# A change to a kernel

A Trainium2 kernel in Tile for eight cores. Each change is traced through the code before it is run; then its result is given, and at the end why.

## The inputs

From the reference program:

~~~python
D_MODEL = 1024
BATCH = 1
SEQ = 256
DEPTH = 1
A_HEADS = 8
A_HEAD_DIM = 64
A_WIDTH = A_HEADS * A_HEAD_DIM
MOBA_BLOCK = 256
MOBA_TOPK = 3
MOBA_QCHUNK = 128
M_HEADS = 4
M_HEAD_DIM = 128
M_WIDTH = M_HEADS * M_HEAD_DIM
M_CONV = 4
M_CHUNK = 64
N_EXPERTS = 32
TOP_K = 4
D_FF = 1024
SWIGLU_LIMIT = 7.0
SWIGLU_ALPHA = 1.702
MOE_BLOCK = 256
ROPE_THETA = 10000.0
EPS = 1e-6
NEG = -1e30
IN_SIZES = (A_WIDTH, A_WIDTH, A_WIDTH, M_WIDTH, M_WIDTH, M_WIDTH, M_WIDTH, M_HEADS, M_HEADS, D_MODEL, D_MODEL)
IN_SPLITS = tuple(sum(IN_SIZES[:i + 1]) for i in range(len(IN_SIZES) - 1))
IN_COLS = sum(IN_SIZES)
kernel_name = 'hybrid_moba_mlstm_moe_block'
_drawn_inputs = setup_float32
def setup_float32(seed: int = 0) -> dict:
    key = jax.random.key(0)
    ks = jax.random.split(key, 18)
    f32 = jnp.float32
    L = DEPTH
    def nrm(k, shape, scale):
        return jax.random.normal(k, shape, f32) * scale
    return {
        'x': nrm(ks[0], (BATCH, SEQ, D_MODEL), 1.0),
        'norm_mix_w': 1.0 + nrm(ks[1], (L, D_MODEL), 0.02),
        'w_in': nrm(ks[2], (L, D_MODEL, IN_COLS), D_MODEL ** -0.5),
        'm_conv_w': nrm(ks[3], (L, M_CONV, 2 * M_WIDTH), M_CONV ** -0.5),
        'm_conv_b': nrm(ks[4], (L, 2 * M_WIDTH), 0.01),
        'm_gate_bias': jnp.concatenate([nrm(ks[5], (L, M_HEADS), 0.1),
                                        3.0 + 3.0 * jax.random.uniform(ks[6], (L, M_HEADS), f32)], axis=-1),
        'm_head_norm_w': 1.0 + nrm(ks[7], (L, M_WIDTH), 0.02),
        'w_branch': nrm(ks[8], (L, A_WIDTH + M_WIDTH, D_MODEL), A_WIDTH ** -0.5),
        'w_out': nrm(ks[9], (L, D_MODEL, D_MODEL), D_MODEL ** -0.5),
        'norm_ffn_w': 1.0 + nrm(ks[10], (L, D_MODEL), 0.02),
        'w_router': nrm(ks[11], (L, D_MODEL, N_EXPERTS), D_MODEL ** -0.5),
        'b_router': nrm(ks[12], (L, N_EXPERTS), 0.01),
        'w_mlp1': nrm(ks[13], (L, N_EXPERTS, D_MODEL, 2 * D_FF), D_MODEL ** -0.5),
        'b_mlp1': nrm(ks[14], (L, N_EXPERTS, 2 * D_FF), 0.01),
        'w_mlp2': nrm(ks[15], (L, N_EXPERTS, D_FF, D_MODEL), D_FF ** -0.5),
        'b_mlp2': nrm(ks[16], (L, N_EXPERTS, D_MODEL), 0.01),
        'norm_final_w': 1.0 + nrm(ks[17], (D_MODEL,), 0.02),
    }
def setup_float32(seed=0):
    import zlib
    import numpy as np
    out = dict(_drawn_inputs(seed))
    spreads = {}
    factors = {'m_conv_b': 3.531,
     'm_head_norm_w': 2.82,
     'b_mlp1': 8.0,
     'b_mlp2': 8.0,
     'norm_final_w': 2.869}
    for name, (base, spread) in spreads.items():
        noise = np.random.default_rng([zlib.crc32(name.encode()), seed]).standard_normal(out[name].shape)
        drawn = base * np.exp(spread * noise) if base else spread * noise
        out[name] = __import__('jax').numpy.asarray(drawn.astype(out[name].dtype))
    for name, factor in factors.items():
        out[name] = (out[name] * factor).astype(out[name].dtype)
    return out
def setup_inputs():
    return {k: jnp.asarray(v).astype(jnp.bfloat16) for k, v in setup_float32(0).items()}
~~~

## The kernel

This version passes the check below. Lines that stand in the diff are not repeated here, as marked.

~~~python
import math
import numpy as np
import concourse.bass as bass
from concourse import mybir
AXES = ("core_a", "core_b", "hbm")
GROUPS = [list(range(8))]
F32, BF, F16 = mybir.dt.float32, mybir.dt.bfloat16, mybir.dt.float16
I32, U32 = mybir.dt.int32, mybir.dt.uint32
ALU = mybir.AluOpType
ACT = mybir.ActivationFunctionType
# ... lines 11 to 16 stand in the diff
        "w_out": (None, None, AXES),
        "w_router": (None, AXES, None),
        "w_mlp1": (None, AXES, None, None),
        "b_mlp1": (None, AXES, None),
        "w_mlp2": (None, AXES, None, None),
        "b_mlp2": (None, AXES, None),
    }
def _tables():
    c16 = np.zeros((128, 128 * 3 + 64 + 64), np.float16)
    r = np.arange(128)
    c16[:, 0:128] = np.eye(128)
    c16[:, 128:256] = r[None, :] > r[:, None]
    c16[:, 256:384] = r[None, :] < r[:, None]
    for m in range(64):
        c16[(m + 32) % 64, 384 + m] = 1.0
# ... lines 32 to 38 stand in the diff
    cs[0:32, 256:512] = -sin
    cs[32:64, 256:512] = sin
    return c16, cs
def kernel(tc, ins, outs):
    nc = tc.nc
    V, S, G, T = nc.vector, nc.scalar, nc.gpsimd, nc.tensor
    x_d = ins["x"]
    w_in = ins["w_in"]
    w1_d, w2_d = ins["w_mlp1"], ins["w_mlp2"]
    c16_np, cs_np = _tables()
    c16_d = nc.inline_tensor(c16_np, name="c16tab")
    cs_d = nc.inline_tensor(cs_np, name="ropetab")
    S.preload_act_table_set("natural_log_exp_and_others")
# ... lines 52 to 58 stand in the diff
    pp = tc.alloc_tile_pool(name="ps", bufs=8, space=bass.MemoryType.PSUM)
    mp = tc.alloc_tile_pool(name="mix", bufs=1)
    mx_pool = tc.alloc_tile_pool(name="mixa", bufs=1)
    def bank(name, dt=F32, parts=128):
        n = 512 if dt == F32 else 1024
        return pp.tile([128, n], dt, name=name, tag="b")
# ... lines 65 to 139 stand in the diff
    for e, i in order[:NB]:
        wch[e, i] = load_c(e, i, wp)
    id16 = c16[:, 0:128]
    su = c16[:, 128:256]
# ... lines 144 to 154 stand in the diff
    epsc = cp.tile([128, 1], F32, name="epsc")
    V.memset(epsc[:], EPS)
    iota = c16[:, 448:512]
    def rsq(out, in_, scale):
# ... lines 159 to 178 stand in the diff
    rr = mp.tile([128, 2], F32, name="rr")
    S.activation(junk[:], x_sb[:, 0, :], ACT.Square, accum_out=ss[:, 0:1])
# ... lines 181 to 195 stand in the diff
        for k in range(8):
            T.matmul(out, lhsT=lhs(k), rhs=xnT[:, k, :], start=start and k == 0, stop=stop and k == 7, **kw)
    gp = bank("gp")
    for j, c in ((0, 897), (1, 896)):
        o = gp[:, j * 256:(j + 1) * 256]
        T.matmul(o, lhsT=gb[0:1, 1 - j:2 - j].to_broadcast([1, 128]), rhs=ones[0:1, :], start=True, stop=False)
        proj(o, lambda k: win[:, k, c:c + 1].to_broadcast([128, 128]), start=False)
    mqk = bank("mqk")
    for j in range(2):
        proj(mqk[:, j * 256:(j + 1) * 256], lambda k: win[:, k, 384 + 128 * j:512 + 128 * j])
    qk = bank("qk")
    for j in range(2):
        proj(qk[0:64, j * 256:(j + 1) * 256], lambda k: win[:, k, 64 * j:64 * j + 64])
    vp = bank("vp")
# ... lines 210 to 215 stand in the diff
    fa, fm = mt("fa"), mt("fm")
    fe = fl = fa
    S.activation(fa[:], fz, ACT.Abs)
    S.activation(fe[:], fa[:], ACT.Exp, scale=-1.0)
    S.activation(fl[:], fe[:], ACT.Ln, bias=one32[:])
    V.tensor_scalar(fm[:], fz, 0.0, None, ALU.min)
    bc, ac, mc = mt("bc"), mt("ac"), mt("mc")
    V.tensor_tensor_scan(bc[:], fm[:], fl[:], 0.0, ALU.add, ALU.subtract)
    V.tensor_tensor(ac[:], iz, bc[:], ALU.subtract)
    V.tensor_tensor_scan(mc[:], ac[:], ac[:], 0.0, ALU.max, ALU.max)
    acp = bank("acp")
    for t in range(2):
        T.matmul(acp[:, t:t + 1], lhsT=ac[0:1, t * 128:(t + 1) * 128], rhs=one32[0:1, :], start=True, stop=True)
    acol = mt("acol", 2)
    V.tensor_copy(acol[:], acp[:, 0:2])
    mx = mt("mx", 256)
    for t in range(2):
        V.scalar_tensor_tensor(mx[:, t * 128:(t + 1) * 128], sl, 1e30, mc[:, t * 128:(t + 1) * 128], ALU.mult, ALU.add)
    wt = mt("wt_", 384)
    S.activation(wt[:, 0:128], mx[:, 0:128], ACT.Exp, bias=acol[:, 0:1], scale=-1.0)
    S.activation(wt[:, 128:256], mc[:, 128:256], ACT.Exp, bias=acol[:, 0:1], scale=-1.0)
    S.activation(wt[:, 256:384], mx[:, 128:256], ACT.Exp, bias=acol[:, 1:2], scale=-1.0)
    en = mt("en")
    bm = en
    V.tensor_tensor(bm[:], bc[:], mc[:], ALU.add)
    S.activation(en[:], bm[:], ACT.Exp, scale=-1.0)
    u = lp.tile([128, 2, 260], F16, name="u")
    V.memset(u[:, :, 0:4], 0.0)
    S.copy(u[:, :, 4:260], mqk[:].rearrange("p (j t) -> p j t", j=2))
    z = bank("z")
    for j in range(2):
        o = z[:, j * 256:(j + 1) * 256]
        T.matmul(o, lhsT=cb[0:1, j * 128:(j + 1) * 128], rhs=ones[0:1, :], start=True, stop=False)
# ... lines 249 to 260 stand in the diff
    T.matmul(sp[:, 0:256], lhsT=zq[:, 256:384], rhs=zq[:, 0:256], start=True, stop=True)
    T.matmul(sp[:, 256:384], lhsT=zq[:, 384:512], rhs=zq[:, 128:256], start=True, stop=True)
    cw_t = mt("cw_t", 384, F16)
    V.scalar_tensor_tensor(cw_t[:], sp[:, 0:384], 128.0 ** -0.5, wt[:], ALU.mult, ALU.mult)
    qs = mt("qs", 512, F16, 64)
    S.copy(qs[:], qk[0:64, :])
    rp = bank("rp")
    T.matmul(rp[0:64, :], lhsT=c16[0:64, 384:448], rhs=qs[:], start=True, stop=True)
    t1, t2, qr = mt("t1", 512, F32, 64), mt("t2", 512, F32, 64), mt("qr", 512, F16, 64)
    for j in range(2):
        sl_ = slice(j * 256, (j + 1) * 256)
        V.tensor_tensor(t1[:, sl_], qk[0:64, sl_], cs[:, 0:256], ALU.mult)
        V.tensor_tensor(t2[:, sl_], rp[0:64, sl_], cs[:, 256:512], ALU.mult)
    G.tensor_tensor(qr[:], t1[:], t2[:], ALU.add)
    sc = bank("sc")
    T.matmul(sc[:, 0:128], lhsT=idb[:], rhs=neg[:], start=True, stop=False)
    T.matmul(sc[:, 256:384], lhsT=idb[:], rhs=neg[:], start=False, stop=False)
    T.matmul(sc[:, 0:128], lhsT=qr[:, 0:128], rhs=qr[:, 256:384], start=False, stop=False)
    T.matmul(sc[:, 128:256], lhsT=qr[:, 128:256], rhs=qr[:, 256:384], start=False, stop=False)
    T.matmul(sc[:, 256:384], lhsT=qr[:, 128:256], rhs=qr[:, 384:512], start=False, stop=True)
    smx, snb, sm, srs = mt("smx", 2), mt("snb", 2), mt("sm", 2), mt("srs", 2)
    V.tensor_reduce(smx[:, 0:1], sc[:, 0:128], AX.X, ALU.max)
    V.tensor_reduce(smx[:, 1:2], sc[:, 128:384], AX.X, ALU.max)
    V.tensor_scalar(snb[:], smx[:], -0.125, None, ALU.mult)
    pe, pn = mt("pe", 384), mt("pn", 384, F16)
    S.activation(pe[:, 0:128], sc[:, 0:128], ACT.Exp, bias=snb[:, 0:1], scale=0.125, accum_out=sm[:, 0:1])
    S.activation(pe[:, 128:384], sc[:, 128:384], ACT.Exp, bias=snb[:, 1:2], scale=0.125, accum_out=sm[:, 1:2])
    V.reciprocal(srs[:], sm[:])
    V.tensor_scalar(pn[:, 0:128], pe[:, 0:128], srs[:, 0:1], None, ALU.mult)
    V.tensor_scalar(pn[:, 128:384], pe[:, 128:384], srs[:, 1:2], None, ALU.mult)
    ptp = bank("ptp", F16)
    for j in range(3):
        T.transpose(ptp[:, j * 128:(j + 1) * 128], pn[:, j * 128:(j + 1) * 128], id16)
    pT = mt("pT", 384, F16)
    S.copy(pT[:], ptp[:, 0:384])
    ysnd = lp.tile([128, 256], F16, name="ysnd")
    yap = bank("yap")
    T.matmul(yap[0:64, 0:256], lhsT=v_sb[:, 0, 0:64], rhs=pT[:, 0:256], start=True, stop=False)
    T.matmul(yap[0:64, 128:256], lhsT=v_sb[:, 1, 0:64], rhs=pT[:, 256:384], start=False, stop=True)
    S.copy(ysnd[0:64, :], yap[0:64, 0:256])
    nd = bank("nd")
    den, num = nd[:, 0:256], nd[:, 256:512]
    T.matmul(den, lhsT=ones[:, 0:128], rhs=cw_t[:, 0:256], start=True, stop=False)
    T.matmul(den[:, 128:256], lhsT=ones[:, 0:128], rhs=cw_t[:, 256:384], start=False, stop=True)
# ... lines 305 to 328 stand in the diff
        with tc.collective(replica_groups=GROUPS, shared_outs=[dst], sems=1) as c:
            inc = c.remote_dma_broadcast_einops(dst, src, remote_sem=c.sems[0], **kw)
            c.wait_inc(c.sems[0], inc, acquire=[dst])
    gather(yall[:], ysnd[:], repeat="R p f -> S p R f")
    ggp = bank("ggp")
    for j in range(2):
# ... lines 335 to 343 stand in the diff
        T.matmul(pm[:, 0:256], lhsT=wb[64:128, r, :], rhs=yall[64:128, r, :], start=r == 0, stop=r == 7, tile_position=(64, 0))
    m1, m2, mg = mt("m1"), mt("m2"), mt("mg", 256, F16)
    V.tensor_tensor(m1[:], pa[:, 0:256], gd[:, 0:256], ALU.mult)
    V.tensor_tensor(m2[:], pm[:, 0:256], gd[:, 256:512], ALU.mult)
    V.tensor_tensor(mg[:], m1[:], m2[:], ALU.add)
    mga = lp.tile([128, 8, 256], F16, name="mga")
    gather(mga[:], mg[:], repeat="R p f -> S p R f")
    hTp = bank("hTp")
    for r in range(8):
        T.matmul(hTp[:, 0:256], lhsT=wo[:, r, :], rhs=mga[:, r, :], start=r == 0, stop=r == 7)
    hop = bank("hop")
    for t in range(2):
        for r in range(8):
            T.matmul(hop[:, t * 128:(t + 1) * 128], lhsT=mga[:, r, t * 128:(t + 1) * 128], rhs=wo[:, r, :], start=r == 0, stop=r == 7)
    hT = mt("hT")
    V.tensor_tensor(hT[:], hTp[:, 0:256], xoT[:], ALU.add)
    ho = cp.tile([128, 256], F32, name="ho")
    V.tensor_tensor(ho[:], hop[:, 0:256], xo[:].rearrange("p t c -> p (t c)"), ALU.add)
    up = bank("up")
    for t in range(2):
        T.matmul(up[:, t * 32:(t + 1) * 32], lhsT=hT[:, t * 128:(t + 1) * 128], rhs=wrs[:], start=True, stop=True)
    pay = lp.tile([128, 194], F32, name="pay")
    payf = pay[:, 128:194]
    S.copy(pay[:, 0:128].bitcast(F16), ho[:])
    V.tensor_copy(payf[:, 0:64], up[:, 0:64])
    hj = mt("hj", 128)
    for t in range(2):
        V.scalar_tensor_tensor(hj[:], ho[:, t * 128:(t + 1) * 128], 1.0, ho[:, t * 128:(t + 1) * 128], ALU.mult, ALU.mult, accum_out=payf[:, 64 + t:65 + t])
    pall = cp.tile([128, 8, 194], F32, name="pall")
    hall = pall[:, :, 0:128].bitcast(F16)
    gather(pall[:], pay[:], repeat="R p f -> S p R f")
# ... lines 375 to 381 stand in the diff
    def et(name, n, dt=F32, **kw):
        return ep.tile([128, n], dt, name=name, **kw)
    us = et("us", 66)
    V.tensor_reduce(us[:], pall[:, :, 128:194].rearrange("p r c -> p c r"), AX.X, ALU.add)
    r2 = et("r2", 2)
    rsq(r2[:], us[:, 64:66], 1.0 / 1024)
    lg = ep.tile([128, 2, 32], F32, name="lg")
    tv = ep.tile([128, 2, 8], F32, name="tv")
    ti = ep.tile([128, 2, 8], U32, name="ti")
    for t in range(2):
        V.scalar_tensor_tensor(lg[:, t, :], us[:, t * 32:(t + 1) * 32], r2[:, t:t + 1], br[:], ALU.mult, ALU.add)
        V.max(tv[:, t, :], lg[:, t, :])
        V.max_index(ti[:, t, :], tv[:, t, :], lg[:, t, :])
    tif = ep.tile([128, 2, 4], F32, name="tif")
    V.tensor_copy(tif[:], ti[:, :, 0:4])
    eq = ep.tile([128, 2, 4, 4], F32, name="eq")
    V.tensor_tensor(
        eq[:], tif[:].unsqueeze(2).to_broadcast([128, 2, 4, 4]),
        own[:].unsqueeze(1).unsqueeze(3).to_broadcast([128, 2, 4, 4]), ALU.is_equal)
    msk = ep.tile([128, 8], F32, name="msk")
    V.tensor_reduce(msk[:], eq[:].rearrange("p t e j -> p (t e) j"), AX.X, ALU.add)
    mskh = ep.tile([128, 8], F16, name="mskh")
    V.tensor_copy(mskh[:], msk[:])
    pos = bank("pos")
    T.matmul(pos[:, 0:8], lhsT=su, rhs=mskh[:], start=True, stop=False)
    T.matmul(pos[:, 4:8], lhsT=ones[:, 0:128], rhs=mskh[:, 0:4], start=False, stop=True)
    T.matmul(pos[:, 8:12], lhsT=ones[:, 0:128], rhs=mskh[:, 0:4], start=True, stop=False)
    T.matmul(pos[:, 8:12], lhsT=ones[:, 0:128], rhs=mskh[:, 4:8], start=False, stop=True)
    pm_ = ep.tile([128, 8], F32, name="pm_")
    V.tensor_scalar(pm_[:], msk[:], -1024.0, 1024.0, ALU.mult, ALU.add)
    posm = ep.tile([128, 8], F32, name="posm")
    V.tensor_tensor(posm[:], pos[:, 0:8], pm_[:], ALU.add)
    cnt = ep.tile([1, 4], I32, name="cnt")
    V.tensor_copy(cnt[:], pos[0:1, 8:12])
    gsub = ep.tile([128, 2, 4], F32, name="gsub")
    V.tensor_tensor(gsub[:], tv[:, :, 0:4], tv[:, :, 0:1].to_broadcast([128, 2, 4]), ALU.subtract)
    gex = ep.tile([128, 2, 4], F32, name="gex")
    S.activation(gex[:], gsub[:], ACT.Exp)
    gsm = et("gsm", 2)
    V.tensor_reduce(gsm[:], gex[:], AX.X, ALU.add)
    grc = et("grc", 2)
    V.reciprocal(grc[:], gsm[:])
    ggt = ep.tile([128, 2, 4], F32, name="ggt")
    V.tensor_tensor(ggt[:], gex[:], grc[:].unsqueeze(2).to_broadcast([128, 2, 4]), ALU.mult)
    geq = ep.tile([128, 2, 4, 4], F32, name="geq")
    V.tensor_tensor(geq[:], eq[:], ggt[:].unsqueeze(2).to_broadcast([128, 2, 4, 4]), ALU.mult)
    gow = et("gow", 8)
    V.tensor_reduce(gow[:], geq[:].rearrange("p t e j -> p (t e) j"), AX.X, ALU.add)
    def dispatch(es, blk):
        ne = len(es)
        P = ep.tile([128, 2, ne, CAP], F16, name="P", tag=f"P{ne}")
        Pg = ep.tile([128, 2, ne, 2, CAP], BF, name="Pg", tag=f"Pg{ne}")
        for t in range(2):
            for i, e in enumerate(es):
                c = t * 4 + e
                pc = posm[:, c:c + 1]
                if blk == 0:
                    V.tensor_scalar(P[:, t, i, :], iota, pc, r2[:, t:t + 1], ALU.is_equal, ALU.mult)
                    for d in range(2):
                        V.tensor_scalar(Pg[:, t, i, d, :], iota, pc, gow[:, c:c + 1], ALU.is_equal, ALU.mult)
                else:
                    oh = ep.tile([128, CAP], F32, name="oh")
                    V.tensor_scalar(oh[:], iota, float(CAP * blk), pc, ALU.add, ALU.is_equal)
                    V.tensor_scalar(P[:, t, i, :], oh[:], r2[:, t:t + 1], None, ALU.mult)
                    for d in range(2):
                        V.tensor_scalar(Pg[:, t, i, d, :], oh[:], gow[:, c:c + 1], None, ALU.mult)
        xg = ep.tile([128, 8, ne * CAP], F16, name="xg", tag=f"xg{ne}")
        per = 2 if ne == 4 else 8
        for k0 in range(0, 8, per):
            b = bank("xgp")
            for k in range(k0, k0 + per):
                o = b[:, (k - k0) * ne * CAP:(k - k0 + 1) * ne * CAP]
                for t in range(2):
                    T.matmul(o, lhsT=hall[:, k, t * 128:(t + 1) * 128], rhs=P[:, t, :, :], start=t == 0, stop=t == 1)
            for k in range(k0, k0 + per):
                o = b[:, (k - k0) * ne * CAP:(k - k0 + 1) * ne * CAP]
                if k % 2:
                    S.mul(xg[:, k, :], o, cols[:, 8 + k:9 + k])
                else:
                    V.tensor_scalar(xg[:, k, :], o, cols[:, 8 + k:9 + k], None, ALU.mult)
        pgt = ep.tile([128, ne, 256], BF, name="pgt", tag=f"pgt{ne}")
        pb = bank("pgp", BF)
        for i in range(ne):
            for t in range(2):
                o = i * 256 + t * 128
# ... lines 467 to 480 stand in the diff
        l = ep.tile([128, 8 * CAP], F32, name="l", tag="l", bufs=2)
# ... lines 482 to 496 stand in the diff
                     start=True, stop=False, tile_position=(32 * e, 64 * h))
        for k in range(8):
            for h in range(2):
                T.matmul(yb[h * 64:h * 64 + 64, :], lhsT=a[:, k, :], rhs=w[4 + k // 4][:, k % 4, h * 512:h * 512 + 512],
                         start=False, stop=k == 7, tile_position=(0, 64 * h))
# ... lines 502 to 544 stand in the diff
        T.matmul(ysum[:, 0:256], lhsT=idb[:], rhs=yrc[:, r, :], start=r == 0, stop=r == 7)
    fpay = ep.tile([128, 130], F32, name="fpay")
    h2 = et("h2", 256)
    V.tensor_tensor(h2[:], ysum[:, 0:256], ho[:], ALU.add)
    fj = et("fj", 128)
    fs = fpay[:, 128:130]
    S.copy(fpay[:, 0:128].bitcast(F16), h2[:])
    for t in range(2):
        V.scalar_tensor_tensor(fj[:], h2[:, t * 128:(t + 1) * 128], 1.0, h2[:, t * 128:(t + 1) * 128], ALU.mult, ALU.mult, accum_out=fs[:, t:t + 1])
    fall = ep.tile([128, 8, 130], F32, name="fall")
    fh = fall[:, :, 0:128].bitcast(F16)
    gather(fall[:], fpay[:], repeat="R p f -> S p R f")
    fss = et("fss", 2)
# ... lines 558 to 564 stand in the diff
        (nc.sync if t else nc.scalar).dma_start(out=outs[0][0, t * 128:(t + 1) * 128, :], in_=ob[:, t, :])
    wq.release()
    ep.release()
    pp.release()
    cp.release()
    wp.release()
~~~

## The check

Each version is built for the chip and then run in the instruction-level simulator with its race detector on. The run must end, and the outputs must be finite and agree with the reference within bounds. A version can fail by a data race, a semaphore race, a deadlock, NaN or inf, wrong values, a read of memory that it has not written, or a refusal by the build. The simulator fills memory that was never written with NaN and refuses most reads of bytes that still belong to an earlier tile. Tile gives a tile its slot at its first write; tiles of one tag take their slots in the order in which the code first writes them, while other ready work may be reordered; a deadlock over slots is found when the kernel is built. The race detector takes semaphore waits and drains, with what follows from them, as order. Queue order serves between TensorE's matmuls and transposes, except in the row-tile case below; on another engine it does not order a compute instruction's write after an earlier compute instruction's read, whatever the distance. It also counts as data races, when nothing orders them, two engines on one PSUM bank and 32-partition quadrant, reads included; two matmuls from different row tiles of one tiling mode into one bank and quadrant; and two Pool instructions in which different Q7 cores both read or both write the same 16 partitions, the cores being counted from each operand's start partition. A wait on an engine's compute instruction covers its earlier compute instructions. Most reads of SBUF or PSUM bytes last written under another tensor's name are refused, padding included.

## Change 1, to the kernel above

~~~diff
--- before.py
+++ after.py
@@ -11,6 +11,7 @@
 AX = mybir.AxisListType
 EPS = 1e-6
 CAP = 64
+DEPTH = 2
 def input_shard_spec():
     return {
         "w_branch": (None, None, AXES),
@@ -32,7 +33,7 @@
     c16[:, 448:512] = np.arange(64)[None, :]
     inv = 10000.0 ** (-np.arange(0, 64, 2, dtype=np.float32) / 64)
     ang = np.arange(256, dtype=np.float32)[:, None] * inv[None, :]
-    cs = np.zeros((64, 512), np.float32)
+    cs = np.zeros((64, 512), np.float16)
     cos, sin = np.cos(ang).T, np.sin(ang).T
     cs[0:32, 0:256] = cos
     cs[32:64, 0:256] = cos
@@ -52,7 +53,7 @@
     pid = nc.partition_id()
     half = pid % 2
     hm = pid // 2
-    oth = pid + 1 - half * 2
+    oth = hm * 2 + 1 - half
     NB = 15
     wp = tc.alloc_tile_pool(name="wts", bufs=NB)
     cp = tc.alloc_tile_pool(name="cst", bufs=1)
@@ -65,75 +66,68 @@
     x_sb = mx_pool.tile([128, 2, 1024], BF, name="x_sb")
     for t in range(2):
         nc.sync.dma_start(out=x_sb[:, t, :], in_=x_d[0, t * 128:(t + 1) * 128, :])
-    wrow = mx_pool.tile([128, 1024], BF, name="wrow")
-    G.dma_start(out=wrow[:], in_=ins["norm_mix_w"][0:1, :].partition_broadcast(128))
     c16 = cp.tile([128, 512], F16, name="c16")
     S.dma_start(out=c16[:], in_=c16_d[:, :])
+    cs = mp.tile([64, 512], F16, name="cs")
+    S.dma_start(out=cs[:], in_=cs_d[:, :])
     win = mp.tile([128, 8, 898], BF, name="win")
-    def seg(eng, at, off, w):
-        eng.dma_start(
-            out=win[:, :, at:at + w],
-            in_=w_in[0, :, bass.ds(off, w)].rearrange("(k p) c -> p k c", p=128),
-        )
-    seg(S, 897, hm + 3588, 1)
-    seg(S, 896, hm + 3584, 1)
-    seg(nc.sync, 384, hm * 128 + 1536, 128)
-    seg(nc.sync, 512, hm * 128 + 2048, 128)
-    seg(nc.sync, 0, pid * 64, 64)
-    seg(nc.sync, 64, pid * 64 + 512, 64)
-    seg(S, 128, pid * 64 + 1024, 64)
-    seg(S, 192, oth * 64 + 2560, 64)
-    seg(S, 256, pid * 64 + 2560, 64)
-    seg(nc.sync, 320, pid * 64 + 3072, 64)
-    seg(nc.sync, 640, pid * 128 + 3592, 128)
-    seg(nc.sync, 768, pid * 128 + 4616, 128)
+    def seg(at, lo, stride, n, off, w):
+        src = w_in[0, :, lo:lo + stride * n].rearrange("d (s c) -> d s c", s=n)
+        for i in range(n):
+            nc.sync.dma_start(
+                out=win[:, :, at + i * w:at + i * w + w],
+                in_=src[:, i, bass.ds(off, w)].rearrange("(k p) c -> p k c", p=128))
+    seg(896, 3584, 4, 2, hm, 1)
+    seg(384, 1536, 512, 2, hm * 128, 128)
+    seg(0, 0, 512, 3, pid * 64, 64)
+    seg(192, 2560, 512, 1, oth * 64, 64)
+    seg(256, 2560, 512, 2, pid * 64, 64)
+    seg(640, 3592, 1024, 2, pid * 128, 128)
     rows = cp.tile([128, 128], BF, name="rows")
     V.memset(rows[:], 0.0)
     cw = ins["m_conv_w"]
+    G.dma_start(out=rows[82:90, :], in_=ins["norm_mix_w"][0, :].rearrange("(k p) -> k p", p=128))
     G.dma_start(out=rows[0:4, :], in_=cw[0, :, bass.ds(hm * 128, 128)])
     G.dma_start(out=rows[4:8, :], in_=cw[0, :, bass.ds(hm * 128 + 512, 128)])
-    G.dma_start(out=rows[8:16, :], in_=ins["norm_ffn_w"][0, :].rearrange("(k p) -> k p", p=128))
-    G.dma_start(out=rows[16:80, :], in_=ins["b_mlp1"][0, :, :].rearrange("e (b p) -> (e b) p", p=128))
-    G.dma_start(out=rows[80:81, 64:128], in_=ins["m_head_norm_w"][0:1, bass.ds(pid * 64, 64)])
-    G.dma_start(out=rows[81:82, :], in_=ins["norm_ffn_w"][0:1, bass.ds(pid * 128, 128)])
-    cb = cp.tile([1, 256], BF, name="cb")
-    G.dma_start(out=cb[:, 0:128], in_=ins["m_conv_b"][0:1, bass.ds(hm * 128, 128)])
-    G.dma_start(out=cb[:, 128:256], in_=ins["m_conv_b"][0:1, bass.ds(hm * 128 + 512, 128)])
     gb = cp.tile([1, 2], BF, name="gb")
     G.dma_start(out=gb[:, 0:1], in_=ins["m_gate_bias"][0:1, bass.ds(hm, 1)])
     G.dma_start(out=gb[:, 1:2], in_=ins["m_gate_bias"][0:1, bass.ds(hm + 4, 1)])
-    cs = mp.tile([64, 512], F32, name="cs")
-    S.dma_start(out=cs[:], in_=cs_d[:, :])
+    cb = mp.tile([1, 256], BF, name="cb")
+    G.dma_start(out=cb[:, 0:128], in_=ins["m_conv_b"][0:1, bass.ds(hm * 128, 128)])
+    G.dma_start(out=cb[:, 128:256], in_=ins["m_conv_b"][0:1, bass.ds(hm * 128 + 512, 128)])
+    G.dma_start(out=rows[80:81, 64:128], in_=ins["m_head_norm_w"][0:1, bass.ds(pid * 64, 64)])
+    G.dma_start(out=rows[81:82, :], in_=ins["norm_ffn_w"][0:1, bass.ds(pid * 128, 128)])
+    G.dma_start(out=rows[8:16, :], in_=ins["norm_ffn_w"][0, :].rearrange("(k p) -> k p", p=128))
+    G.dma_start(out=rows[16:80, :], in_=ins["b_mlp1"][0, :, :].rearrange("e (b p) -> (e b) p", p=128))
     xo = cp.tile([128, 2, 128], BF, name="xo")
     G.dma_start(out=xo[:], in_=x_d[0, :, bass.ds(pid * 128, 128)].rearrange("(t p) c -> p t c", p=128))
+    wr = cp.tile([128, 32], BF, name="wr")
+    G.dma_start(out=wr[:], in_=ins["w_router"][0, :, :])
+    brr = cp.tile([1, 32], BF, name="brr")
+    G.dma_start(out=brr[:], in_=ins["b_router"][0:1, :])
+    own = cp.tile([128, 4], F32, name="own")
+    own_d = nc.inline_tensor(np.arange(32, dtype=np.float32).reshape(8, 4), name="owntab")
+    G.dma_start(out=own[:], in_=own_d[bass.ds(pid, 1), :].partition_broadcast(128))
+    b2 = cp.tile([128, 1024], BF, name="b2")
+    for e in range(4):
+        G.dma_start(out=b2[32 * e:32 * e + 1, :], in_=ins["b_mlp2"][0, e:e + 1, :])
+    wfr = mp.tile([1, 1024], BF, name="wfr")
+    G.dma_start(out=wfr[:], in_=ins["norm_final_w"][:].unsqueeze(0))
     wb = mp.tile([128, 8, 128], BF, name="wb")
     nc.sync.dma_start(out=wb[0:64, :, :], in_=ins["w_branch"][0, 0:512, :].rearrange("(r p) c -> p r c", p=64))
     nc.sync.dma_start(out=wb[64:128, :, :], in_=ins["w_branch"][0, 512:1024, :].rearrange("(r p) c -> p r c", p=64))
     wo = mp.tile([128, 8, 128], BF, name="wo")
     nc.sync.dma_start(out=wo[:], in_=ins["w_out"][0, :, :].rearrange("(r p) c -> p r c", p=128))
-    wr = cp.tile([128, 32], BF, name="wr")
-    G.dma_start(out=wr[:], in_=ins["w_router"][0, :, :])
-    br = cp.tile([128, 32], BF, name="br")
-    G.dma_start(out=br[:], in_=ins["b_router"][0:1, :].partition_broadcast(128))
-    b2 = cp.tile([128, 1024], BF, name="b2")
-    for e in range(4):
-        G.dma_start(out=b2[32 * e:32 * e + 1, :], in_=ins["b_mlp2"][0, e:e + 1, :])
-    own = cp.tile([128, 4], F32, name="own")
-    own_d = nc.inline_tensor(np.arange(32, dtype=np.float32).reshape(8, 4), name="owntab")
-    G.dma_start(out=own[:], in_=own_d[bass.ds(pid, 1), :].partition_broadcast(128))
-    wfin = cp.tile([128, 1024], BF, name="wfin")
-    G.dma_start(out=wfin[:], in_=ins["norm_final_w"][:].unsqueeze(0).partition_broadcast(128))
-    def load_w(e):
-        return [load_c(e, i, wp) for i in range(6)]
+    chunk_dmas = []
+    SYNC = mybir.DependencyInfo(mybir.DependencyClass.Sync, mybir.DependencyReason.DATA)
     def load_c(e, i, pool):
-        t = pool.tile([128, 8, 512], BF, name="wt", tag="wt")
-        if i < 4:
-            t = t[:].rearrange("p a b -> p (a b)").rearrange("p (k f) -> p k f", k=2)
-            src = w1_d[0, e, i * 256:(i + 1) * 256, :]
-        else:
-            t = t[:].rearrange("p a b -> p (a b)").rearrange("p (k f) -> p k f", k=4)
-            src = w2_d[0, e, (i - 4) * 512:(i - 3) * 512, :]
-        nc.sync.dma_start(out=t, in_=src.rearrange("(k p) f -> p k f", p=128))
+        t = pool.tile([128, 4096], BF, name="wt", tag="wt")
+        k, src = (2, w1_d[0, e, i * 256:(i + 1) * 256, :]) if i < 4 else (4, w2_d[0, e, (i - 4) * 512:(i - 3) * 512, :])
+        t = t[:].rearrange("p (k f) -> p k f", k=k)
+        d = nc.sync.dma_start(out=t, in_=src.rearrange("(k p) f -> p k f", p=128))
+        if len(chunk_dmas) >= DEPTH:
+            tc.add_manual_dep(d.ins, chunk_dmas[-DEPTH].ins.name, SYNC, reason="bounded weight queue")
+        chunk_dmas.append(d)
         return t
     order = [(e, i) for e in range(4) for i in range(6)]
     wch = {}
@@ -144,11 +138,11 @@
     sl = c16[:, 256:384]
     idb = cp.tile([128, 128], BF, name="idb")
     V.tensor_copy(idb[:], id16)
-    neg = cp.tile([128, 128], BF, name="neg")
+    neg = mp.tile([128, 128], BF, name="neg")
     V.tensor_scalar(neg[:], su, -1e30, None, ALU.mult)
     ones = cp.tile([128, 256], BF, name="ones")
     V.memset(ones[:], 1.0)
-    mean = cp.tile([128, 128], BF, name="mean")
+    mean = mp.tile([128, 128], BF, name="mean")
     V.memset(mean[:], 1.0 / 128)
     one32 = cp.tile([128, 1], F32, name="one32")
     V.memset(one32[:], 1.0)
@@ -159,20 +153,6 @@
         ln = cp.tile(list(out.shape), F32, name="rsq_ln", tag=f"rsq{out.shape[1]}")
         S.activation(ln[:], in_, ACT.Ln, bias=epsc[0:out.shape[0], :], scale=scale)
         S.activation(out, ln[:], ACT.Exp, scale=-0.5)
-    cps = bank("cps", BF)
-    T.transpose(cps[:, 0:128], rows[:], idb[:])
-    cols = cp.tile([128, 128], F32, name="cols")
-    V.tensor_copy(cols[:], cps[:, 0:128])
-    diag = mp.tile([128, 8, 128], BF, name="diag")
-    for j in range(8):
-        G.tensor_scalar(diag[:, j, :], idb[:], cols[:, j:j + 1], None, ALU.mult)
-    xops = bank("xops", BF)
-    for t in range(2):
-        T.transpose(xops[:, t * 128:(t + 1) * 128], xo[:, t, :], idb[:])
-    xoT = mp.tile([128, 256], BF, name="xoT")
-    V.tensor_copy(xoT[:], xops[:, 0:256])
-    wrs = cp.tile([128, 32], F32, name="wrs")
-    V.tensor_scalar(wrs[:], wr[:], cols[:, 81:82], None, ALU.mult)
     ss = mp.tile([128, 2], F32, name="ss")
     junk = mx_pool.tile([128, 1024], BF, name="junk")
     junk2 = mx_pool.tile([128, 1024], BF, name="junk2")
@@ -181,15 +161,28 @@
     V.scalar_tensor_tensor(junk2[:], x_sb[:, 1, :], 1.0, x_sb[:, 1, :], ALU.mult, ALU.mult, accum_out=ss[:, 1:2])
     xn = mx_pool.tile([128, 2, 1024], F16, name="xn")
     xnT = mp.tile([128, 8, 256], F16, name="xnT")
-    for t in range(2):
-        rsq(rr[:, t:t + 1], ss[:, t:t + 1], 1.0 / 1024)
-        V.scalar_tensor_tensor(xn[:, t, :], x_sb[:, t, :], rr[:, t:t + 1], wrow[:], ALU.mult, ALU.mult)
+    rsq(rr[:], ss[:], 1.0 / 1024)
+    tps = []
+    for t in range(2):
+        V.tensor_scalar(xn[:, t, :], x_sb[:, t, :], rr[:, t:t + 1], None, ALU.mult)
         tp = bank("tp", F16)
         for k in range(8):
             T.transpose(tp[:, k * 128:(k + 1) * 128], xn[:, t, k * 128:(k + 1) * 128], id16)
-        src = tp[:].rearrange("p (k t) -> p k t", k=8)
-        S.copy(xnT[:, 0:4, t * 128:(t + 1) * 128], src[:, 0:4, :])
-        V.tensor_copy(xnT[:, 4:8, t * 128:(t + 1) * 128], src[:, 4:8, :])
+        tps.append(tp)
+    cps = bank("cps", BF)
+    T.transpose(cps[:, 0:128], rows[:], idb[:])
+    cols = cp.tile([128, 128], F32, name="cols")
+    V.tensor_copy(cols[:], cps[:, 0:128])
+    for t in range(2):
+        for k in range(8):
+            src, dst, c = tps[t][:, k * 128:(k + 1) * 128], xnT[:, k, t * 128:(t + 1) * 128], cols[:, 82 + k:83 + k]
+            if k % 2:
+                S.mul(dst, src, c)
+            else:
+                V.tensor_scalar(dst, src, c, None, ALU.mult)
+    diag = mp.tile([128, 8, 128], BF, name="diag")
+    for j in range(8):
+        G.tensor_scalar(diag[:, j, :], idb[:], cols[:, j:j + 1], None, ALU.mult)
     mx_pool.release()
     lp = tc.alloc_tile_pool(name="mixb", bufs=1, reuse_waits="tile")
     def proj(out, lhs, start=True, stop=True, **kw):
@@ -210,6 +203,8 @@
     for t in range(2):
         for k in range(8):
             T.matmul(vp[:, t * 192:(t + 1) * 192], lhsT=xnT[:, k, t * 128:(t + 1) * 128], rhs=win[:, k, 128:320], start=k == 0, stop=k == 7)
+    op_ = bank("op_")
+    proj(op_[64:128, 0:256], lambda k: win[:, k, 320:384], tile_position=(0, 64))
     fz, iz = gp[:, 0:256], gp[:, 256:512]
     def mt(name, n=256, dt=F32, parts=128):
         return lp.tile([parts, n], dt, name=name)
@@ -249,12 +244,13 @@
         for w in range(4):
             T.matmul(o, lhsT=diag[:, j * 4 + w, :], rhs=u[:, j, w + 1:w + 257], start=False, stop=w == 3)
     ze = mt("ze", 512)
-    S.activation(ze[:], z[:], ACT.Exp, scale=-1.0)
-    zd = ze
-    V.tensor_scalar(zd[:], ze[:], 1.0, None, ALU.add)
+    def sigmoid(dst, src, one):
+        S.activation(dst, src, ACT.Exp, scale=-1.0)
+        S.activation(dst, dst, ACT.Ln, bias=one)
+        S.activation(dst, dst, ACT.Exp, scale=-1.0)
+    sigmoid(ze[:], z[:], one32[:])
     zq = mt("zq", 512, F16)
-    V.reciprocal(zd[:], zd[:])
-    V.tensor_tensor(zq[:], z[:], zd[:], ALU.mult)
+    V.tensor_tensor(zq[:], z[:], ze[:], ALU.mult)
     v_sb = lp.tile([128, 2, 192], F16, name="v_sb")
     S.copy(v_sb[:], vp[:, 0:384].rearrange("p (t c) -> p t c", t=2))
     sp = bank("sp")
@@ -305,24 +301,18 @@
     T.matmul(num, lhsT=v_sb[:, 0, 64:192], rhs=cw_t[:, 0:256], start=True, stop=False)
     T.matmul(num[:, 128:256], lhsT=v_sb[:, 1, 64:192], rhs=cw_t[:, 256:384], start=False, stop=True)
     dd = en
-    hh, hsq, hr = mt("hh"), mt("hsq", 256, BF), mt("hr")
+    hsq, hr, oe, hg = mt("hsq", 256, BF), mt("hr"), mt("oe"), mt("hg")
+    S.activation(hsq[:], num, ACT.Square)
     V.scalar_tensor_tensor(dd[:], den, -1.0, en[:], ALU.mult, ALU.max)
     V.tensor_tensor(dd[:], dd[:], den, ALU.max)
-    V.reciprocal(dd[:], dd[:])
-    V.tensor_tensor(hh[:], num, dd[:], ALU.mult)
-    S.activation(hsq[:], hh[:], ACT.Square)
+    S.activation(dd[:], dd[:], ACT.Square, scale=math.sqrt(EPS))
     msp = bank("msp")
     T.matmul(msp[:, 0:256], lhsT=mean[:], rhs=hsq[:], start=True, stop=True)
-    rsq(hr[:], msp[:, 0:256], 1.0)
-    op_ = bank("op_")
-    proj(op_[64:128, 0:256], lambda k: win[:, k, 320:384], tile_position=(0, 64))
-    oe, og = mt("oe"), mt("og")
-    od = oe
-    S.activation(oe[64:128, :], op_[64:128, 0:256], ACT.Exp, scale=-1.0)
-    G.tensor_scalar(od[64:128, :], oe[64:128, :], 1.0, None, ALU.add)
-    V.reciprocal(og[64:128, :], od[64:128, :])
-    hg = mt("hg")
-    V.scalar_tensor_tensor(hg[64:128, :], hh[64:128, :], cols[64:128, 80:81], og[64:128, :], ALU.mult, ALU.mult)
+    V.tensor_tensor(hr[:], dd[:], msp[:, 0:256], ALU.add)
+    S.activation(hr[:], hr[:], ACT.Ln)
+    S.activation(hr[:], hr[:], ACT.Exp, scale=-0.5)
+    sigmoid(oe[64:128, :], op_[64:128, 0:256], one32[64:128, :])
+    V.scalar_tensor_tensor(hg[64:128, :], num[64:128, :], cols[64:128, 80:81], oe[64:128, :], ALU.mult, ALU.mult)
     V.tensor_tensor(ysnd[64:128, :], hg[64:128, :], hr[64:128, :], ALU.mult)
     yall = lp.tile([128, 8, 256], F16, name="yall")
     def gather(dst, src, **kw):
@@ -335,9 +325,23 @@
         proj(ggp[:, j * 256:(j + 1) * 256], lambda k: win[:, k, 640 + 128 * j:768 + 128 * j])
     ge = mt("ge", 512)
     gd = ge
-    S.activation(ge[:], ggp[:], ACT.Exp, scale=-1.0)
-    G.tensor_scalar(gd[:], ge[:], 1.0, None, ALU.add)
-    V.reciprocal(gd[:], gd[:])
+    sigmoid(ge[:], ggp[:], one32[:])
+    xops = bank("xops", BF)
+    for t in range(2):
+        T.transpose(xops[:, t * 128:(t + 1) * 128], xo[:, t, :], idb[:])
+    xoT = mp.tile([128, 256], BF, name="xoT")
+    V.tensor_copy(xoT[:], xops[:, 0:256])
+    wrs = cp.tile([128, 32], F32, name="wrs")
+    V.tensor_scalar(wrs[:], wr[:], cols[:, 81:82], None, ALU.mult)
+    brp = bank("brp")
+    T.matmul(brp[:, 0:32], lhsT=ones[0:1, 0:128], rhs=brr[:], start=True, stop=True)
+    br = cp.tile([128, 32], F32, name="br")
+    V.tensor_copy(br[:], brp[:, 0:32])
+    wfin = cp.tile([128, 1024], BF, name="wfin")
+    for h in range(2):
+        wfp = bank("wfp")
+        T.matmul(wfp[:], lhsT=ones[0:1, 0:128], rhs=wfr[0:1, h * 512:(h + 1) * 512], start=True, stop=True)
+        S.copy(wfin[:, h * 512:(h + 1) * 512], wfp[:])
     pa, pm = bank("pa"), bank("pm")
     for r in range(8):
         T.matmul(pa[:, 0:256], lhsT=wb[0:64, r, :], rhs=yall[0:64, r, :], start=r == 0, stop=r == 7)
@@ -375,7 +379,7 @@
     lp.release()
     mp.release()
     ep = tc.alloc_tile_pool(name="moe", bufs=1)
-    NB2 = 3
+    NB2 = 4
     wq = tc.alloc_tile_pool(name="wts2", bufs=NB2, reuse_waits="tile")
     for n, (e, i) in enumerate(order[NB:]):
         wch[e, i] = load_c(e, i, wq if n < NB2 else wp)
@@ -467,14 +471,20 @@
                 T.transpose(pb[:, o:o + 128], Pg[:, t, i, :, :], idb[:])
         S.copy(pgt[:], pb[:, 0:ne * 256])
         return xg, pgt
-    def expert(e, xg, col, w):
-        hg_, hl_ = bank("hg_"), bank("hl_")
-        for k in range(8):
-            wk = w[k // 2]
-            for b in range(16):
-                hb = hg_ if b < 8 else hl_
-                T.matmul(hb[:, (b % 8) * CAP:(b % 8 + 1) * CAP], lhsT=wk[:, k % 2, b * 128:(b + 1) * 128],
-                         rhs=xg[:, k, col:col + CAP], start=k == 0 and b % 8 == 0, stop=k == 7 and b % 8 == 7)
+    def mlp1(e, xg, col, w, stream=False):
+        hb = [bank("hg_"), bank("hl_")]
+        def mm(k, b):
+            T.matmul(hb[b // 8][:, (b % 8) * CAP:(b % 8 + 1) * CAP], lhsT=w[k // 2][:, k % 2, b * 128:(b + 1) * 128],
+                     rhs=xg[:, k, col:col + CAP], start=k == 0 and b % 8 == 0, stop=k == 7 and b % 8 == 7)
+        if stream:
+            for k in range(8):
+                for b in range(16):
+                    mm(k, b)
+        else:
+            for b0 in (0, 8):
+                for k in range(8):
+                    for b in range(b0, b0 + 8):
+                        mm(k, b)
         def bias(lo):
             return cols[:, 16 + e * 16 + lo:24 + e * 16 + lo].unsqueeze(2).to_broadcast([128, 8, CAP])
         g = ep.tile([128, 8 * CAP], F32, name="g", tag="g", bufs=2)
@@ -482,15 +492,17 @@
         gx = ep.tile([128, 8 * CAP], F32, name="gx", tag="gx", bufs=2)
         a = ep.tile([128, 8, CAP], F16, name="a", tag="a", bufs=2)
         v3 = "p (b c) -> p b c"
-        V.tensor_tensor(g[:].rearrange(v3, b=8), hg_[:].rearrange(v3, b=8), bias(0), ALU.add)
+        V.tensor_tensor(g[:].rearrange(v3, b=8), hb[0][:].rearrange(v3, b=8), bias(0), ALU.add)
         V.tensor_scalar(g[:], g[:], 7.0, None, ALU.min)
         S.activation(gx[:], g[:], ACT.Exp, scale=-1.702)
-        V.tensor_tensor(l[:].rearrange(v3, b=8), hl_[:].rearrange(v3, b=8), bias(8), ALU.add)
+        S.activation(gx[:], gx[:], ACT.Ln, bias=one32[:])
+        S.activation(gx[:], gx[:], ACT.Exp, scale=-1.0)
+        V.tensor_tensor(l[:].rearrange(v3, b=8), hb[1][:].rearrange(v3, b=8), bias(8), ALU.add)
         V.tensor_scalar(l[:], l[:], 7.0, -7.0, ALU.min, ALU.max)
-        G.tensor_scalar(gx[:], gx[:], 1.0, None, ALU.add)
-        V.reciprocal(gx[:], gx[:])
         V.tensor_tensor(g[:], g[:], gx[:], ALU.mult)
         V.scalar_tensor_tensor(a[:].rearrange("p b c -> p (b c)"), l[:], 1.0, g[:], ALU.add, ALU.mult)
+        return a
+    def mlp2(e, a, w):
         yb = bank("yb")
         for h in range(2):
             T.matmul(yb[h * 64:h * 64 + 64, :], lhsT=ones[32 * e:32 * e + 1, 0:64], rhs=b2[32 * e:32 * e + 1, h * 512:h * 512 + 512],
@@ -502,43 +514,41 @@
         ye = ep.tile([128, 512], BF, name="ye", tag="ye", bufs=2)
         S.copy(ye[:], yb[:])
         return ye
-    def scatter(ye, pgt, i, yp, first, last):
+    yp = []
+    def scatter(ye, pgt, i, last):
+        first = not yp
+        if first:
+            yp.extend(bank(f"yp{j}") for j in range(4))
         for t in range(2):
             for h in range(2):
                 T.matmul(yp[t * 2 + h][:], lhsT=pgt[h * 64:h * 64 + 64, i, t * 128:(t + 1) * 128], rhs=ye[h * 64:h * 64 + 64, :],
                          start=first, stop=last, tile_position=(64 * h, 0))
+    def overflow(e, blk, n, w):
+        with tc.If(n > CAP * blk):
+            xg_, pgt_ = dispatch([e], blk)
+            scatter(mlp2(e, mlp1(e, xg_, 0, w), w), pgt_, 0, False)
+            if blk < 3:
+                overflow(e, blk + 1, n, w)
     xg, pgt = dispatch([0, 1, 2, 3], 0)
-    yp = None
+    eng = (mybir.EngineType.PE, mybir.EngineType.Activation, mybir.EngineType.DVE)
+    ns = [nc.values_load(cnt[0:1, e:e + 1], engines=eng, min_val=0, max_val=256) for e in range(4)]
+    ws = [[wch[e, i] for i in range(6)] for e in range(4)]
+    a = mlp1(0, xg, 0, ws[0])
     for e in range(4):
-        ye = expert(e, xg, e * CAP, [wch[e, i] for i in range(6)])
-        if yp is None:
-            yp = [bank(f"yp{i}") for i in range(4)]
-        scatter(ye, pgt, e, yp, e == 0, e == 3)
-    ysb = ep.tile([128, 8, 2, 128], BF, name="ysb")
+        nxt = mlp1(e + 1, xg, (e + 1) * CAP, ws[e + 1]) if e < 2 else None
+        ye = mlp2(e, a, ws[e])
+        if e == 3:
+            overflow(e, 1, ns[e], ws[e])
+        scatter(ye, pgt, e, e == 3)
+        if e < 3:
+            overflow(e, 1, ns[e], ws[e])
+        a = nxt if e != 2 else mlp1(3, xg, 3 * CAP, ws[3], stream=True)
+    ysb = ep.tile([128, 8, 2, 128], BF, name="ysb", tag="xg4")
     for t in range(2):
         for h in range(2):
             src = yp[t * 2 + h][:].rearrange("p (s c) -> p s c", s=4)
             (S.copy if h else V.tensor_copy)(ysb[:, h * 4:h * 4 + 4, t, :], src)
-    def overflow(e, blk):
-        w = load_w(e)
-        xg_, pgt_ = dispatch([e], blk)
-        ye = expert(e, xg_, 0, w)
-        for t in range(2):
-            q = [bank("q0"), bank("q1")]
-            for h in range(2):
-                T.matmul(q[h][:], lhsT=pgt_[h * 64:h * 64 + 64, 0, t * 128:(t + 1) * 128], rhs=ye[h * 64:h * 64 + 64, :],
-                         start=True, stop=True, tile_position=(64 * h, 0))
-                d = ysb[:, h * 4:h * 4 + 4, t, :]
-                V.tensor_tensor(d, d, q[h][:].rearrange("p (s c) -> p s c", s=4), ALU.add)
-    def over_from(e, n, blk):
-        with tc.If(n > CAP * blk):
-            overflow(e, blk)
-            if blk < 3:
-                over_from(e, n, blk + 1)
-    for e in range(4):
-        n = nc.values_load(cnt[0:1, e:e + 1], min_val=0, max_val=256)
-        over_from(e, n, 1)
-    yrc = ep.tile([128, 8, 256], BF, name="yrc")
+    yrc = ep.tile([128, 8, 256], BF, name="yrc", tag="yrc")
     gather(yrc[:], ysb[:].rearrange("p s t c -> p s (t c)"), rearrange="R p S f -> S p R f")
     ysum = bank("ysum")
     for r in range(8):
@@ -558,7 +568,7 @@
     V.tensor_reduce(fss[:], fall[:, :, 128:130].rearrange("p r c -> p c r"), AX.X, ALU.add)
     fr = et("fr", 2)
     rsq(fr[:], fss[:], 1.0 / 1024)
-    ob = ep.tile([128, 2, 1024], BF, name="ob")
+    ob = ep.tile([128, 2, 1024], BF, name="ob", tag="yrc")
     for t in range(2):
         V.scalar_tensor_tensor(ob[:, t, :].rearrange("p (r c) -> p r c", r=8), fh[:, :, t * 128:(t + 1) * 128], fr[:, t:t + 1],
                                wfin[:].rearrange("p (r c) -> p r c", r=8), ALU.mult, ALU.mult)
~~~

### Trace

1. The hunks in order.
- `DEPTH = 2`.
- The rope table and `cs` become F16.
- `oth` is rewritten.
- `seg` reads a strided view of `w_in`. `wrow` goes and rows 82:90 take `norm_mix_w`. `cb` moves to `mp`, and `brr` and `wfr` replace two broadcasts. `load_c` gains a manual dependency. `neg` and `mean` move to `mp`.
- `xn` loses its weight, which is applied on the copies out of `tps`.
- `op_` is written earlier.
- Sigmoids become Exp, Ln, Exp.
- The head norm is refactored on `num`.
- `xops`, `wrs`, `br` and `wfin` are produced later.
- `NB2` is 4.
- `expert` splits into `mlp1` and `mlp2`. Overflow scatters into `yp` inside `tc.If`, using resident weights.
- `ysb` shares tag `xg4`, and `ob` shares tag `yrc`.

2. `oth = hm * 2 + 1 - half`: pid 0 gives 1, pid 5 gives 4, pid 7 gives 6, so the range is 0..7. `seg(896, 3584, 4, 2, hm, 1)` fills win 896 from 3584+hm and 897 from 3588+hm. `seg(0, 0, 512, 3, pid*64, 64)` fills 0, 64 and 128 from pid*64, +512 and +1024. `seg(256, ...)` fills 256 from 2560 and 320 from 3072. `seg(640, 3592, 1024, 2, ...)` ends at 5640 = IN_COLS. Columns 0..897 are all covered, with the old sources.

3. Does the norm weight reach the right element? Row 82+k, column p holds w[128k+p]. After the transpose it is `cols[p, 82+k]`, and `xnT[p,k,t]` is feature 128k+p. `rows` is memset whole before its DMAs, so the transpose reads no unwritten byte. Odd k goes to ScalarE and even k to VectorE on one `tps` bank; Tile serialises two engines on one bank of one tensor. `rr` needs both `ss` columns, and each is written by one accumulator.

4. Head norm: `dd` becomes EPS*dd², and `hr` is (mean(num²)+EPS*dd²)^-0.5. num*hr equals (num/dd)/sqrt(mean((num/dd)²)+EPS), which is the old value. `hg` reads one PSUM operand (`num`) and SBUF `oe`, both starting at partition 64. `nd` is read by ScalarE and VectorE, ordered as one tensor. The sum is positive, so Ln is finite. Exp, Ln and Square need no new kind of function, and the preloaded set holds exp and ln.

5. PSUM slots in the mixer: could the early `op_` starve the eight banks? By `z` the holders are at most gp, mqk, qk, vp, op_, acp and z, seven. `sp` is the eighth. gp frees after `ac` and mqk after `u`, neither of which waits on a later bank. `rp`, `sc` and `ptp` take those slots. Later op_, nd, msp and ggp coexist with room. No cycle.

6. `wfr`, `brr`: each [1, n] row meets `ones[0:1, 0:128]` in a K=1 matmul, a copy of exact bf16 values. `br`, `wrs` and `xoT` are written before `lg`, `up` and `hT` in code. The tensors moved to `mp` have their last reads before `mp.release()`.

7. Space in the MoE phase, in bytes padded to 32.
- wp: 15*8192 = 122880.
- wq: 4*8192 = 32768.
- cp: c16 1024, rows 256, gb 32, xo 512, wr 64, brr 64, own 32, b2 2048, idb 256, ones 512, one32, epsc and rsq2 96, cols 512, wrs 128, br 128, wfin 2048, ho 1024, pall 6208; sum 14944.
- ep: smalls 1344, the ne=4 set 9216, the ne=1 set 2304, oh 256, g/gx/l 12288, a and ye 4096, yrc 4096, fpay 544, h2 1024, fj 512, fall 4160, fss and fr 64; sum 39904.

The total is 210496 against about 208 KiB. The old layout by the same count is 212448, so the extra chunk is paid for by the shared tags and the removed 1024-byte rsq buffer.

8. Space in the mixer: mp is 29280 (win 14368, xnT 4096, wfr, wb, wo and diag 8192, cs 1024, cb and xoT 1024, neg and mean 512, ss and rr 64). lp sums to about 42960 over its printed tiles. With 122880 and 14944 that is 210064, about 2,800 under the limit.

9. Weight queue: chunk n waits for chunk n-2, always an earlier DMA. Chunks 15..18 go to wq. Chunks 19..23 go to wp and need the slots of 0..4, released after expert 0's last read, now in `overflow(0, ...)`. Does anything before that read need 19..23? Experts 1 and 2 use 6..17. `mlp1(3)` comes after `overflow(2, ...)`. So the chain is acyclic, and the stream order consumes late chunks as they land.

10. `a`, bufs=2: a0 and a1 are live, then `mlp2(0)` frees a0. Overflow (0,1) takes that slot and frees it in its own `mlp2`. Nested (0,2) needs a slot while a1 waits for the next trip. Would it be handed a1's slot? Slots come from a free pool, so it gets the freed one. At e=2 no next `a` is held; at e=3 likewise. `g`, `gx` and `l` die inside `mlp1`. PSUM in the branch: four `yp` banks held, four left for xgp, pgp, hg_/hl_ and yb in turn, each freed before the fifth is needed.

11. `yp` accumulation: `start` is true only for the first scatter, once per bank. Overflow passes `last` False. For e=3 overflow precedes the final scatter, so `stop` comes last. Bank `t*2+h` sees row tile 64h only, so no row-tile conflict. `mlp1` order: bank 0 starts at k=0, b=0 and stops at k=7, b=7; bank 1 the same with b=8..15. In stream order each bank also has its start first.

12. Conditional engines: `values_load` covers PE, Activation and DVE. The branch holds `dispatch` (V, T, S), `mlp1` (T, V, S; its GpSimd add is gone) and `mlp2` and `scatter` (T, S). No DMA or Pool instruction remains inside, so no engine lacks the value. The chunk 19 DMA on the sync queue must wait for readers inside the block; Tile generates that.

13. Shared tags: `ysb` is 4096 bytes like `xg4`, whose last reader is `mlp1(3)`, and all four t,h copies fill it. `ob` is 4096 like `yrc`; the `ysum` matmuls finish before `ob` is written, through fall and fr. It is fully written before output.

14. Weighing: arithmetic, banks and bytes all close. The riskiest new access is the chunk 19..23 overwrite of weights that a conditional block may read, closed by `load_c(e, i, wq if n < NB2 else wp)` taking a tracked slot, and by `mlp1(3, ..., stream=True)` standing after `overflow(2, ...)`. Residual risk lies in Tile's handling of a three-engine If. The forecast is a pass.

Verdict before the run: it passes the check (chance of passing: 77 in 100).

### Result

The version deadlocked.

~~~text
concourse.bass_interp.DeadlockException: Deadlock detected!
Tile wt_611 (needed by I-612, InstDMACopy from kernel.py::127) is waiting for a slot of tag 'wt' (without tag= or offset=, a tile's tag is its name) of pool 'wts' (bufs=15); all of that tag's slots are held by wt_172, wt_174, wt_176, wt_178, wt_180, wt_182, wt_184, wt_186, wt_188, wt_190, wt_192, wt_194, wt_196, wt_198, wt_200.
Tile a_1275 (needed by I-1098, BassTileConditionalBlock from kernel.py::527) is waiting for a slot of tag 'a' (without tag= or offset=, a tile's tag is its name) of pool 'moe' (bufs=2); only 1 of that tag's slots is held (by a_1059), but this control-flow block can't start until as many are free as its body uses.
If the tiles on a line above must be live at the same time, raise bufs= for their tag or give some of them another tag.
Core 0, ins I-614, InstDMACopy from kernel.py::127 deadlocked waiting for instruction I-612, InstDMACopy from kernel.py::127 to start in instruction I-614
Core 0, ins I-616, InstDMACopy from kernel.py::127 deadlocked waiting for instruction I-612, InstDMACopy from kernel.py::127 to complete in instruction I-616
Core 0, ins I-1736, InstMatmult from kernel.py::477 deadlocked waiting for instruction I-1286, InstMatmult from kernel.py::508 to start in instruction I-1736
Core 0, ins I-1736, InstMatmult from kernel.py::477 deadlocked waiting for instruction I-1710, InstMatmult from kernel.py::508 to start in instruction I-1736
Core 0, ins I-1736, InstMatmult from kernel.py::477 deadlocked waiting for instruction I-1498, InstMatmult from concourse/k
~~~

## Trying a fix

I-1098, the conditional block at line 527, wants slots of tag `a` (bufs=2). Only a_1059 holds one: it is expert 1's `a`, from `nxt = mlp1(e + 1, ...)`, read by `mlp2` only after `overflow(0, 1, ...)`. The block reserves before starting, and three nested levels each write an `a`, so one free slot is not enough. wt_611 waits for weights that the blocked overflow still reads. The call order in change 1 set this off; step 10 counted live tiles. One repair is to keep tiles held across the If out of the body's tags. One other place shares the slip: at e=3 `ye` is held across `overflow(3, ...)`; the `yp` banks share tag `b` with the body too. Separate tags cure each; a third `a` buffer might be reserved too.

~~~diff
--- before.py
+++ after.py
@@ -379,4 +379,7 @@
     lp.release()
     mp.release()
+    pp.release()
+    pp = tc.alloc_tile_pool(name="ps2", bufs=4, space=bass.MemoryType.PSUM)
+    py = tc.alloc_tile_pool(name="psy", bufs=4, space=bass.MemoryType.PSUM)
     ep = tc.alloc_tile_pool(name="moe", bufs=1)
     NB2 = 4
@@ -472,5 +475,5 @@
         S.copy(pgt[:], pb[:, 0:ne * 256])
         return xg, pgt
-    def mlp1(e, xg, col, w, stream=False):
+    def mlp1(e, xg, col, w, stream=False, over=False):
         hb = [bank("hg_"), bank("hl_")]
         def mm(k, b):
@@ -491,5 +494,5 @@
         l = ep.tile([128, 8 * CAP], F32, name="l", tag="l", bufs=2)
         gx = ep.tile([128, 8 * CAP], F32, name="gx", tag="gx", bufs=2)
-        a = ep.tile([128, 8, CAP], F16, name="a", tag="a", bufs=2)
+        a = ep.tile([128, 8, CAP], F16, name="a", tag="ao" if over else "a", bufs=1 if over else 2)
         v3 = "p (b c) -> p b c"
         V.tensor_tensor(g[:].rearrange(v3, b=8), hb[0][:].rearrange(v3, b=8), bias(0), ALU.add)
@@ -503,5 +506,5 @@
         V.scalar_tensor_tensor(a[:].rearrange("p b c -> p (b c)"), l[:], 1.0, g[:], ALU.add, ALU.mult)
         return a
-    def mlp2(e, a, w):
+    def mlp2(e, a, w, over=False):
         yb = bank("yb")
         for h in range(2):
@@ -512,5 +515,5 @@
                 T.matmul(yb[h * 64:h * 64 + 64, :], lhsT=a[:, k, :], rhs=w[4 + k // 4][:, k % 4, h * 512:h * 512 + 512],
                          start=False, stop=k == 7, tile_position=(0, 64 * h))
-        ye = ep.tile([128, 512], BF, name="ye", tag="ye", bufs=2)
+        ye = ep.tile([128, 512], BF, name="ye", tag="yeo" if over else "ye", bufs=1)
         S.copy(ye[:], yb[:])
         return ye
@@ -519,5 +522,5 @@
         first = not yp
         if first:
-            yp.extend(bank(f"yp{j}") for j in range(4))
+            yp.extend(py.tile([128, 512], F32, name=f"yp{j}", tag="y") for j in range(4))
         for t in range(2):
             for h in range(2):
@@ -527,5 +530,5 @@
         with tc.If(n > CAP * blk):
             xg_, pgt_ = dispatch([e], blk)
-            scatter(mlp2(e, mlp1(e, xg_, 0, w), w), pgt_, 0, False)
+            scatter(mlp2(e, mlp1(e, xg_, 0, w, over=True), w, over=True), pgt_, 0, False)
             if blk < 3:
                 overflow(e, blk + 1, n, w)
@@ -576,4 +579,5 @@
     wq.release()
     ep.release()
+    py.release()
     pp.release()
     cp.release()
~~~

No tile outside the branch now holds a slot of a tag in which the branch first writes a tile: `a` and `ye` are split, and `yp` has its own four banks. The other four serve both bodies, whose largest printed need at once is within four. Tag `ao` adds 1024 bytes; `ye` and `yeo` together keep the old two buffers. The total is 211520 against about 208 KiB. The new risks are the PSUM pool exchange in mid-kernel and races or build faults that the deadlock hid. Chance of passing: 66 in 100.

The patched version passed the check.

The deadlock is gone and the check passes; the version was not run on a chip. The patch cures the fault. "so one free slot is not enough" is not a count per level: tag `ao` has one slot for three levels. The hunks for `ye` and the `yp` banks, with the pool exchange, were not tested alone, and no message named them. Given up: the outer `ye` has one buffer, and other banks rotate through four.

## Why change 1 failed

The deciding rule comes from the message: a control-flow block "can't start until as many are free as its body uses". Under tag `a` with its two slots the body counted as using both. The patched version starts the same three levels on a tag of one slot, so the count is not simply one slot per level; how Tile forms it is not printed. Before the change each `expert` call wrote and read its own `a`, and `overflow` came after the loop, so none was live there. In change 1 expert 1's `a` is freed only by `mlp2(1)`. That call first writes `yb` of tag `b`, after banks of the same tag in the body, so it cannot go ahead of the block to free the slot.

On a chip. The build stops while the instructions are being ordered, so no program exists and nothing reaches a chip.

The trace in hindsight. Step 10 went wrong. It asked whether nested (0,2) would be handed a1's slot and closed with "Slots come from a free pool, so it gets the freed one", treating the branch as straight code that takes slots one at a time. The block needs its slots free before it starts. The printed code showed `nxt` computed before `overflow(e, 1, ns[e], ws[e])` and read after it, with only two `a` slots shared with three nested bodies.

"At e=3 likewise" is true of `a`, but step 10 never asked the question of tag `ye`. At e=3 `ye = mlp2(e, a, ws[e])` precedes the overflow and `scatter(ye, pgt, e, e == 3)` follows it, so `ye` is live across the block. That is likely the same trap; the patched version splits the tag, and no run tested it alone. Step 10's sentence on PSUM in the branch also counts peak use only: with four `yp` banks held it finds four enough because each is freed before the fifth is needed. The four held banks share tag `b` with the body's banks, so the same question about the block's start was open there. No message settles it for the banks.

Step 9's order of the chunks holds, and the patched version keeps it. Chunk 19 waits for expert 0's last read, which stands inside the block that cannot start, so the line on `wt_611` is a consequence and not a second cycle. Step 14's forecast of a pass inherited the error of step 10.

To carry over. When a `tc.If` body allocates from tags used outside it, list the tiles live across the block and compare the slots left with what the body, nested levels included, needs free at its start. Peak liveness inside the body does not settle that.
